# A change to a kernel

A Trainium2 kernel in raw Bass. Each change is traced through the code before it is run; then its result is given, and at the end why.

## The inputs

From the reference program:

~~~python
D_MODEL = 1024
BATCH = 1
SEQ = 256
DEPTH = 1
RET_HEADS = 8
RET_DK = 64
RET_DV = 128
DN_HEADS = 8
DN_DK = 128
DN_DV = 128
CHUNK = 128
SHORT_CONV = 4
FFN_CONV = 3
D_FF = 2816
ROPE_BASE = 10000.0
EPS = 1e-6
GN_EPS = 1e-5
RET_QK = RET_HEADS * RET_DK
RET_V = RET_HEADS * RET_DV
DN_QK = DN_HEADS * DN_DK
DN_V = DN_HEADS * DN_DV
SPLITS = (RET_QK, RET_QK, RET_V, RET_V, DN_QK, DN_QK, DN_V, DN_V, DN_HEADS, DN_HEADS, D_MODEL, D_MODEL)
D_IN = sum(SPLITS)
DN_CONV_CH = 2 * DN_QK + DN_V
DEPTH_2 = 2
N_META = 16
N_MIXERS = 2
EXPAND = 2
D_INNER = EXPAND * D_MODEL
RMS_EPS = 1e-6
N_RWKV_LAYERS = (DEPTH_2 + 1) // 2
N_MLA_LAYERS = DEPTH_2 // 2
RWKV_HEAD = 64
RWKV_HEADS = D_INNER // RWKV_HEAD
DECAY_LORA = 64
AAA_LORA = 64
RWKV_WIDTHS = (D_INNER, D_INNER, D_INNER, D_INNER, DECAY_LORA, AAA_LORA)
N_LERP = len(RWKV_WIDTHS)
RWKV_IN = sum(RWKV_WIDTHS)
GN_EPS_2 = 64e-5
MLA_HEADS = 16
QK_NOPE = 128
QK_ROPE = 64
V_HEAD = 128
Q_LORA = 512
KV_LORA = 256
Q_BLOCK = 128
def setup_inputs(seed=0):
    out = dict(first_inputs(seed))
    for name, value in second_inputs(seed + 1).items():
        if name != "x":
            out[name + "_2"] = value
    return out
def setup_inputs(seed=0):
    import zlib
    import numpy as np
    out = dict(_drawn_inputs(seed))
    spreads = {}
    factors = {'ffn_conv_b': 3.617,
     'rwkv_k_k_2': 3.21,
     'rwkv_ln_w_2': 2.977,
     'mla_q_norm_2': 5.043,
     'mla_kv_norm_2': 3.786,
     'rwkv_ln_b_2': 3.705}
    for name, (base, spread) in spreads.items():
        noise = np.random.default_rng([zlib.crc32(name.encode()), seed]).standard_normal(out[name].shape)
        drawn = base * np.exp(spread * noise) if base else spread * noise
        out[name] = __import__('jax').numpy.asarray(drawn.astype(out[name].dtype))
    for name, factor in factors.items():
        out[name] = (out[name] * factor).astype(out[name].dtype)
    return out
~~~

## The kernel

This version passes the check below. Parts that the changes do not touch are left out, as marked.

~~~python
from contextlib import ExitStack
import numpy as np
import concourse.bass as bass
from concourse import mybir
F32 = mybir.dt.float32
F32R = mybir.dt.float32r
ALU = mybir.AluOpType
ACT = mybir.ActivationFunctionType
AX_X = mybir.AxisListType.X
P = 128
D = 1024
DT = D // P
T1 = 256
# ... lines 14 to 17 left out
DFF = 2816
FT = DFF // P
# ... lines 20 to 25 left out
AH = 16
LEVELS = 7
# ... lines 28 to 32 left out
SCORES = META + CH + T2
SQUARES = 6 * DT + 2 + 4
# ... lines 35 to 40 stand in the diff
CB = 16
UB = 8
HALVES = 3
SLOTS = 6
# ... lines 45 to 52 left out
def weight_order():
# ... lines 54 to 71 left out
    for m in range(FT):
        order += outs("w_up", 0, [m], DT) + outs("w_up", DFF, [m], DT)
    order += outs("w_down", 0, range(8), FT)
# ... lines 75 to 152 left out
def ring_slots():
# ... lines 154 to 157 left out
    last = [max((d for d in range(c) if slots[d] == s), default=None) for c, s in enumerate(slots)]
    return slots, times, last
SLOT, TIMES, REPLACES = ring_slots()
# ... lines 161 to 229 left out
def build(nc, xT, metaT, wstream, vecs, consts, decays, wdbda, wlora, gains, out):
    ctx = ExitStack()
    with ctx:
        def sb(name, shape):
            return ctx.enter_context(nc.sbuf_tensor(name, shape, F32))
        sems = {}
        def S(name):
            if name not in sems:
                sems[name] = ctx.enter_context(nc.semaphore(name))
            return sems[name]
# ... lines 240 to 245 left out
        sd = sb("sd", [P, T2])
        rs = sb("rs", [P, T2])
        with ExitStack() as over_arena:
            arena = over_arena.enter_context(nc.sbuf_tensor("arena", [P, ARENA], F32))
            ring = over_arena.enter_context(nc.sbuf_tensor("ring", [P, SLOTS * CB * P], F32))
        def part(name, shape, dtype=F32R):
            return over_arena.enter_context(nc.sbuf_tensor(name, shape, dtype))
        with ExitStack() as over_arena:
            part("up_to_qk", [P, AT_QK], F32)
            in_hi = part("in_hi", [P, DT, T1])
            part("up_to_scores", [P, AT_SCORES - AT_QK - DT * T1], F32)
            w_lo1 = part("w_lo1", [P, HALVES, UB * P])
            part("up_to_cols", [P, AT_COLS - AT_SCORES - HALVES * UB * P], F32)
# ... lines 259 to 264 stand in the diff
            prod_hi, prod_lo = part("prod_hi", [P, FT, T1]), part("prod_lo", [P, FT, T1])
        with ExitStack() as over_arena:
            part("up_to_w_hi3", [P, W_HI_RW + HALVES * UB * P], F32)
            cqn_hi, cqn_lo = part("cqn_hi", [P, 4, T1]), part("cqn_lo", [P, 4, T1])
            ckvn_hi, ckvn_lo = part("ckvn_hi", [P, 2, T2]), part("ckvn_lo", [P, 2, T2])
            vg_hi, vg_lo = part("vg_hi", [P, DT, T2]), part("vg_lo", [P, DT, T2])
            om_hi = part("om_hi", [P, AH, T1])
            gain_post = part("gain_post", [P, D], F32)
        with ExitStack() as over_arena:
            part("up_to_om", [P, AT_OM], F32)
            om_lo = part("om_lo", [P, AH, T1])
        with ExitStack() as over_arena:
            x_lo, x_hi = part("x_lo", [P, 3, DT, T2]), part("x_hi", [P, 3, DT, T2])
            xg_hi = part("xg_hi", [P, DT, T2])
            part("up_to_w_hi", [P, W_HI_RW - 7 * DT * T2], F32)
            w_hi_rw = part("w_hi_rw", [P, HALVES, UB * P])
            part("up_to_xg_lo", [P, XG_LO - W_HI_RW - HALVES * UB * P], F32)
            xg_lo = part("xg_lo", [P, DT, T2])
            part("up_to_ring", [P, ARENA - XG_LO - DT * T2], F32)
            ring_lo = part("ring_lo", [P, SLOTS * CB * P])
        taken = [0]
        def area(at, *dims, of=None):
            n = int(np.prod(dims))
            assert at + n <= ARENA, (at, n)
            v = (arena if of is None else of)[:, at:at + n]
# ... lines 290 to 295 left out
            taken[0] = at + n
            return v
        raw = area(0, 24, T1 + 3)
        dz, gr, gd = area(0, 8, T1), area(2048, 8, T1), area(4096, 8, T1)
        conv = area(6216, 24, T1)
# ... lines 301 to 313 left out
        rows = area(taken[0], 6, T1)
# ... lines 315 to 319 left out
        base = 6216 + 6144 + 2048
# ... lines 321 to 409 left out
        atanh = sd[:, 0:T1]
# ... lines 411 to 420 left out
        def V(name, t, rows_=P):
            return vec[0:rows_, VOFF[name] + t:VOFF[name] + t + 1]
# ... lines 423 to 445 left out
        starts = np.cumsum([0] + outputs)
        assert starts[-1] == NBLOCKS, (starts[-1], NBLOCKS)
# ... lines 448 to 457 stand in the diff
        unit_start += [rw_block + (i + 1) * UB for i in range(GATES_FIRST, PAIRS + 3 * PAIRS)]
        rw_pairs, rw_end = ffn_end + PAIRS - GATES_WHOLE, len(unit_start)
        assert rw_block % CB == 0 and HALF_RING[0] * CB > rw_block and rw_end % 2 == 0
        head_block = NBLOCKS - 8 * IT - 4 * UB * (AH // 2)
        mla_block = head_block - (DT + 4 * DT + 4 * UB)
        unit_start += list(range(mla_block, NBLOCKS, UB))
        head_unit = rw_end + (head_block - mla_block) // UB
        out_unit = len(unit_start) - 8 * IT // UB
        assert head_block % CB == 0 and ffn_end % 2 == 0 and mla_block % UB == 0
        unit_at = {b: i for i, b in enumerate(unit_start)}
        def units_ahead(block):
            return min(rw_end + max(block - mla_block, 0) // UB + HALVES, len(unit_start))
        def down_units(b):
            return min(up_units + 3 + FT * (b + 1) // UB, ffn_end)
        def ends_output(i):
            end = unit_start[i] + UB
            return int(np.searchsorted(starts, end)) if end in starts else None
        def unit_used(i):
            if end_of_unit[i] is not None:
                return S("proj_done"), end_of_unit[i]
            return S("unit_used"), sum(1 for n in range(i + 1) if end_of_unit[n] is None)
        end_of_unit = [ends_output(i) for i in range(len(unit_start))]
        def ring_at(b):
            return SLOT[b // CB] * CB * P + b % CB * P
        def wait_loaded(engine, c):
            engine.wait_ge(loaded[SLOT[c]], 16 * TIMES[c])
        def unit(i):
            at = ring_at(unit_start[i])
# ... lines 486 to 491 stand in the diff
            whole, hi, lo, c = unit(i)
            wait_loaded(engine, c)
            engine.wait_ge(S("w_hi_ready"), i + 1)
            ops.tensor_tensor(lo, whole, hi.bitcast(F32), ALU.subtract).then_inc(S(signal), 1)
        @block.sync
        def _(sp):
# ... lines 498 to 501 left out
            for c in range(NCHUNKS):
                last = REPLACES[c]
                if c == HALF_RING[1]:
                    sp.wait_ge(S("rw_pair_done"), PAIRS)
                    sp.dma_start(gain_post[:, :], gains).then_inc(S("vec_loaded"), 16)
                if last is not None and last * CB in unit_at and unit_at[last * CB] < ffn_end:
                    sp.wait_ge(S("w_lo_even"), unit_at[last * CB] // 2 + 1)
                    sp.wait_ge(S("w_lo_odd"), unit_at[last * CB] // 2 + 1)
                elif last is not None:
                    sp.wait_ge(S("proj_done"), last_reader[last])
                sp.dma_start(ring[:, SLOT[c] * CB * P:(SLOT[c] + 1) * CB * P], wstream[c])\
                  .then_inc(loaded[SLOT[c]], 16)
                if c in (16, 384 // CB + SLOTS):
# ... lines 515 to 531 left out
        def _(pe):
# ... lines 533 to 535 left out
            def weights(width=1):
                b = blk[0]
                c = b // CB
# ... lines 539 to 541 left out
                at = ring_at(b)
                blk[0] += width
                return ring[:, at:at + width * P]
# ... lines 545 to 550 left out
            def project(rhs, kt, T, signal=None, base=0):
                b = free_bank()
                for k in range(kt):
                    if signal is not None:
                        pe.wait_ge(S(signal), base + k + 1)
                    ins = nc.tensor.matmul(b[:, 0:T], weights(), rhs(k), start=k == 0, stop=k == kt - 1)
                ins.then_inc(S("proj_done"), 1)
            def project_split(x_hi, x_lo, kt, signal=None, base=0, T=T1):
                b = free_bank()
                for k in range(kt):
                    j = (blk[0] - unit_start[0]) % UB
                    i = unit_at[blk[0] - j]
                    if j == 0:
                        pe.wait_ge(S(("w_lo_even", "w_lo_odd")[i % 2]), i // 2 + 1)
                    blk[0] += 1
                    if signal is not None:
                        pe.wait_ge(S(signal), base + k + 1)
                    hi, lo = [x[:, j * P:(j + 1) * P] for x in unit(i)[1:3]]
                    nc.tensor.matmul(b[:, 0:T], hi, x_hi[:, k, :], start=k == 0, stop=False)
                    nc.tensor.matmul(b[:, 0:T], hi, x_lo[:, k, :], start=False, stop=False)
                    ins = nc.tensor.matmul(b[:, 0:T], lo, x_hi[:, k, :], start=False, stop=k == kt - 1)
                    if j == UB - 1 and k != kt - 1:
                        ins.then_inc(S("unit_used"), 1)
                ins.then_inc(S("proj_done"), 1)
# ... lines 575 to 647 left out
            for g in range(4):
# ... lines 649 to 654 left out
                pe.wait_ge(S("ret_sq"), g + 1)
                if g >= 2:
# ... lines 657 to 663 stand in the diff
            ins.then_inc(S("cols_done"), 1)
            ret_fill("cols")
# ... lines 666 to 684 left out
            def dn_begin(g):
                hs = (2 * g, 2 * g + 1)
                for i, hd in enumerate(hs):
                    nc.tensor.matmul(bank[2][:, i * T1:(i + 1) * T1], sel[0:8, hd, :], rows[0:8, 2, :], start=True, stop=True)
                for i, hd in enumerate(hs):
                    ins = nc.tensor.matmul(bank[3][:, i * T1:(i + 1) * T1], sel[0:8, hd, :], rows[0:8, 0, :], start=True, stop=True)
                ins.then_inc(S("dn_bcast"), 1)
                for m, hd, t in dn_tiles(g):
                    ins = nc.tensor.matmul(bank[4][:, m * P:(m + 1) * P], conv[:, hd, t], conv[:, hd, t], start=True, stop=True)
# ... lines 694 to 696 left out
            def dn_grams(g):
                for m, hd, t in dn_tiles(g):
                    nc.tensor.matmul(bank[5][:, m * P:(m + 1) * P], conv[:, hd, t], conv[:, 8 + hd, t], start=True, stop=True)
                for m, hd, t in dn_tiles(g):
                    nc.tensor.transpose(bank[6][:, m * P:(m + 1) * P], conv[:, 16 + hd, t], C("ident"))
# ... lines 702 to 772 left out
            pe.wait_ge(S("dn_gated"), 3)
            first_two = [free_bank(), free_bank()]
            for ks in (range(6), range(6, DT)):
                if ks[0] == 6:
                    pe.wait_ge(S("dn_gated"), 4)
                for m in range(2):
                    for k in ks:
# ... lines 780 to 789 stand in the diff
            for k in range(DT):
                if k == DT - 2:
# ... lines 792 to 796 left out
            for m in range(1, UP_EARLY):
                project(lambda k: hg[:, k, :], DT, T1)
            for m in range(UP_EARLY, 2 * FT):
                project_split(u_hi, u_lo, DT, "u_lo_ready" if m == UP_EARLY else None, DT)
            for m in range(DT):
                project_split(prod_hi, prod_lo, FT, None if m else "prod_split")
# ... lines 803 to 833 left out
            def fill(upto):
                while filled[0] < upto:
# ... lines 836 to 842 left out
                    elif q == 0 and j == R_V:
                        pe.wait_ge(S("prod_split"), FT + k + 1)
# ... lines 845 to 879 left out
            def grams(p, c):
# ... lines 881 to 883 left out
                at = 256 if c == 0 else 0
# ... lines 885 to 890 left out
            def turned_grams(p):
                for c in (1, 2, 0):
                    t0, n = RCH[c]
                    at = (320, 0, P)[c]
# ... lines 895 to 1149 left out
            def project_out(first, last):
                for n in range(first, last):
# ... lines 1152 to 1170 left out
                    ins.then_inc(S("unit_used" if end_of_unit[i] is None else "proj_done"), 1)
# ... lines 1172 to 1202 left out
        def _(act):
            taken_n = [0]
# ... lines 1205 to 1210 left out
            def take(out, func=ACT.Copy, rows_=slice(0, P), n=T1, **kw):
                i = taken_n[0]
                taken_n[0] += 1
# ... lines 1214 to 1218 left out
            def norm_root(T, width):
                norm_n[0] += 1
                act.wait_ge(S("norm_sum"), norm_n[0])
                nc.scalar.activation(sd[:, 0:T], bank[2][:, 0:T], ACT.Sqrt, bias=eps_col(0), scale=1.0 / width)\
                    .then_inc(S("norm_sd"), 1)
            def norm_of_h(base, T):
                for t in range(DT):
                    if base is not None:
                        act.wait_ge(S("h_tile"), base + t + 1)
# ... lines 1228 to 1230 left out
            def split_hi(upto):
                while split[0] < min(upto, len(unit_start)):
                    i = split[0]
                    split[0] += 1
                    whole, hi, _, c = unit(i)
                    wait_loaded(act, c)
                    if i >= HALVES:
                        act.wait_ge(*unit_used(i - HALVES))
                    nc.scalar.activation(hi, whole, ACT.Copy).then_inc(S("w_hi_ready"), 1)
            def root_table():
                nc.scalar.activation(eps_col(3), eps_col(0), ACT.Sqrt)
            def take_for_sum(outs, base):
# ... lines 1243 to 1257 stand in the diff
                taken_n[0] += 1
                if b is None:
# ... lines 1260 to 1265 left out
            nc.scalar.activation(sd[:, 0:1], raw[:, 0, 0:1], ACT.Sqrt)
# ... lines 1267 to 1277 left out
            split_hi(HALVES)
            act.wait_ge(S("vec_loaded"), 16)
            act.wait_ge(S("con_loaded"), 16)
            for b in range(2, 8):
                if b >= 4:
                    split_hi(b - 4 + HALVES)
                take(qkraw[:, b, :])
            for g in range(2):
                for t in range(2):
                    take(vtok[:, t, g * 512:(g + 1) * 512], n=512)
                if g == 0:
                    split_hi(4 + HALVES)
            def take_conv(b):
                i = taken_n[0]
                taken_n[0] += 1
                act.wait_ge(S("proj_done"), i + 1)
                nc.scalar.activation(raw[:, b, 3:], bank[i % 2][:, 0:T1], ACT.Copy)
                w = V("dn_conv_w", 72 + CONV_FROM[b // 8] + b % 8)
                nc.scalar.activation(conv[:, b, :], bank[i % 2][:, 0:T1], ACT.Copy, scale=w).then_inc(S("proj_taken"), 1)
            def conv_silu(s):
                act.wait_ge(S("conv_done"), s + 1)
                nc.scalar.activation(conv[:, 8 * s:8 * s + 8, :], conv[:, 8 * s:8 * s + 8, :], ACT.Silu)\
                    .then_inc(S("conv_silu"), 1)
            act.wait_ge(S("raw_zeroed"), 1)
            for b in range(24):
                split_hi(4 + b + HALVES)
# ... lines 1304 to 1306 left out
            split_hi(28 + HALVES)
            conv_silu(0)
            conv_silu(1)
            for b in range(8):
                take(rgate[:, b, :])
                split_hi(min(28 + 1 + b + HALVES, first_units))
                if b == 0:
# ... lines 1314 to 1324 stand in the diff
                    b = ret_took[0]
                    take((dz, gr)[b // 8][:, b % 8, :])
                    ret_took[0] += 1
            for hd in range(H1):
# ... lines 1329 to 1331 left out
                if hd == 2:
                    act.wait_ge(S("proj_taken"), 44)
# ... lines 1334 to 1342 stand in the diff
                ret_take(f"c{g}")
                act.wait_ge(S("ret_var"), g + 1)
# ... lines 1345 to 1351 left out
            for n in range(8):
                if n == 0:
                    nc.scalar.activation(sq2, conv[:, 0:2, :].rearrange("p a b -> p (a b)"), ACT.Square).then_inc(S("l2_sq"), 1)
# ... lines 1355 to 1361 left out
                if n < 7:
                    nc.scalar.activation(sq2, conv[:, 2 * n + 2:2 * n + 4, :].rearrange("p a b -> p (a b)"), ACT.Square)\
                        .then_inc(S("l2_sq"), 1)
                else:
                    act.wait_ge(S("proj_taken"), taken_n[0])
# ... lines 1367 to 1386 left out
                                               scale=cols[:, 40 + hd:41 + hd])
                ins.then_inc(S("dn_toks"), 1)
# ... lines 1389 to 1394 stand in the diff
                nc.scalar.activation(Em, Em, ACT.Exp).then_inc(S("dn_exp"), 1)
                for i in range(2):
                    ins = nc.scalar.activation(eg[:, i, :], bank[2][:, i * T1 + P:(i + 1) * T1], ACT.Exp)
# ... lines 1398 to 1405 left out
                for l in range(1, LEVELS):
                    act.wait_ge(S("dn_t"), 6 * g + l)
                    nc.scalar.activation(Td, bank[3][:, 0:2 * P].rearrange("p (a b) -> p a b", a=2), ACT.Copy).then_inc(S("dn_t_taken"), 1)
                    if l == LEVELS - 1:
# ... lines 1410 to 1412 left out
                    ins.then_inc(S("dn_even"), 1)
                    if l + 1 < LEVELS:
# ... lines 1415 to 1420 stand in the diff
                nc.scalar.activation(vn0, bank[2][:, 256:512], ACT.Copy).then_inc(S("dn_wv_taken"), 1)
                dn_take(dn_fill_end(g, "wv"))
# ... lines 1423 to 1428 left out
                act.wait_ge(S("dn_o"), g + 1)
                nc.scalar.activation(sq2, bank[5][:, :], ACT.Square).then_inc(S("dn_o_sq"), 1)
# ... lines 1431 to 1438 stand in the diff
                take(up[:, b, 2:])
                if b < 2:
# ... lines 1441 to 1446 left out
            def take_up(m, j):
                i = taken_n[0]
                taken_n[0] += 1
# ... lines 1450 to 1452 left out
                nc.scalar.activation(upc[:, s, :], bank[i % 2][:, 0:T1], ACT.Identity, scale=V("ffn_conv_w", 2 * 44 + j * FT + m),
                                     bias=V("ffn_conv_b", j * FT + m)).then_inc(S("proj_taken"), 1)
            def round_prod(m):
                act.wait_ge(S("ffn_prod"), m + 1)
# ... lines 1457 to 1463 stand in the diff
                act.wait_ge(S("ffn_prod"), m - 1)
                take_up(m, 0)
                if m == 2:
                    up_silu(1)
                split_hi(n + 4)
# ... lines 1469 to 1472 left out
            split_hi(up_units + 3)
            up_silu(FT - 1)
            round_prod(FT - 1)
            root_table()
            for b in range(DT):
                split_hi(down_units(b))
# ... lines 1479 to 1484 left out
                nc.scalar.activation(sqw[:, b, META:], h[:, b, META:], ACT.Square, scale=V("g_final", b)).then_inc(S("norm_sq"), 1)
# ... lines 1486 to 1488 left out
            nc.scalar.activation(sd[:, META:], bank[3][:, META:T2], ACT.Sqrt, bias=eps_col(4), scale=1.0 / D)
            nc.scalar.activation(sd[:, 0:META], bank[3][:, 0:META], ACT.Sqrt, bias=eps_col(0), scale=1.0 / D).then_inc(S("norm_sd"), 1)
# ... lines 1491 to 1497 left out
            split_hi(ffn_end + 1)
# ... lines 1499 to 1513 left out
            for g in range(PAIRS):
                if g == GATES_FIRST:
                    act.wait_ge(S("proj_done"), taken_n[0] + 1)
# ... lines 1517 to 1528 left out
            def square_key(q):
                act.wait_ge(S("proj_taken"), taken_n[0] - (q > 0))
                nc.scalar.activation(kk2, gin[:, q % 2, 2, :], ACT.Square, scale=V("rwkv_k_k_2", q)).then_inc(S("rw_kk2"), 1)
# ... lines 1532 to 1563 left out
            def exponentials(q):
# ... lines 1565 to 1568 left out
                nc.scalar.activation(Wp, dd, ACT.Exp, scale=-DECAY_C).then_inc(S("rw_w"), 1)
# ... lines 1570 to 1691 left out
            for t in range(0, DT, 2):
                act.wait_ge(S("h_tile"), 3 * DT + t + 2)
                for i in (t, t + 1):
                    nc.scalar.activation(vg[:, i, :], h[:, i, :], ACT.Copy, scale=V("norm_pre_2", 8 + i)).then_inc(S("hg_ready"), 1)
# ... lines 1696 to 1797 left out
            for half in range(2):
                act.wait_ge(S("proj_done"), first_out + 4 * half + 4)
                for t in range(2):
                    if t:
                        act.wait_ge(S("proj_taken"), taken_n[0] + 2 * half + 1)
# ... lines 1803 to 1814 left out
        def _(dve):
# ... lines 1816 to 1822 left out
            def norm(outs, srcs, gains, T, signal, **kw):
# ... lines 1824 to 1826 left out
                for o, s, g in zip(outs, srcs, gains):
                    ins = V_.scalar_tensor_tensor(out=o, in0=s, scalar=g, in1=rs[:, 0:T], op0=ALU.mult, op1=ALU.mult)
                    if signal is not None:
                        ins.then_inc(S(signal), 1)
                if signal is None:
# ... lines 1832 to 1835 left out
            for t in range(DT):
                V_.tensor_scalar(xm[:, t, :], h[:, t, META:], V("g_mix", t), None, ALU.mult).then_inc(S("hg_ready"), 1)
            norm([u[:, t, 0:T1] for t in range(DT)], [h[:, t, META:] for t in range(DT)],
                 [V("g_mix", t) for t in range(DT)], T1, "u_tile")
            evens = [0]
            def split_even(upto):
                while 2 * evens[0] < min(upto, len(unit_start)):
                    split_lo(dve, V_, 2 * evens[0], "w_lo_even")
                    evens[0] += 1
            both = [first_units]
            def split_both(upto):
                while both[0] < upto:
                    split_lo(dve, V_, both[0], ("w_lo_even", "w_lo_odd")[both[0] % 2])
                    both[0] += 1
            for t in range(DT):
                dve.wait_ge(S("u_tile"), t + 1)
                dve.wait_ge(S("u_hi_ready"), t + 1)
                V_.tensor_tensor(in_lo[:, t, :], u[:, t, 0:T1], in_hi[:, t, :].bitcast(F32), ALU.subtract).then_inc(S("u_lo_ready"), 1)
# ... lines 1854 to 1863 left out
                ins = V_.tensor_tensor(qkraw[:, 2 * g:2 * g + 2, :], bank[3 + g][:, :].rearrange("p (a b) -> p a b", a=2),
                                       over(sin_rs if g < 2 else sinb, 2), ALU.mult)
# ... lines 1866 to 1878 stand in the diff
                for c in range(2):
                    t = slice(c * CH, (c + 1) * CH)
# ... lines 1881 to 1887 stand in the diff
                dve.wait_ge(S("proj_taken"), 12 + 8 * (s + 1))
                for n, tap in enumerate((0, 1, 2)):
                    if s < 2 or n == 0:
                        split_even(min(ahead + 2 * n + 2, first_units))
                    elif n == 2:
                        split_even(first_units - 2)
                        rows_abs()
                        split_even(first_units)
                    for b in range(8):
                        w = V("dn_conv_w", tap * 24 + first + b)
                        src, dst = raw[:, 8 * s + b, tap:tap + T1], conv[:, 8 * s + b, :]
# ... lines 1899 to 1902 left out
            for hd in range(H1):
# ... lines 1904 to 1907 left out
                V_.tensor_tensor(sT[:, hd % 2, 0:256], bank[3 + hd % 2][:, 0:256], decay[hd], ALU.mult)
                V_.tensor_tensor(sT[:, hd % 2, 256:384], bank[3 + hd % 2][:, 256:384], decay[hd][:, 0:128], ALU.mult)\
# ... lines 1910 to 1918 stand in the diff
                link(V_.reciprocal(rn, rn))
                for i in range(2):
                    hd = 2 * g + i
                    ins = V_.scalar_tensor_tensor(out=ro[:, hd, :], in0=bank[7 - 3 * (g % 2)][:, i * T1:(i + 1) * T1],
                                                  scalar=V("ret_norm_g", hd), in1=rn[:, i * T1:(i + 1) * T1], op0=ALU.mult, op1=ALU.mult)
# ... lines 1924 to 1927 left out
            for s, sc in ((0, 1.0), (1, float(DN_SCALE))):
                for g in range(4):
# ... lines 1930 to 1933 left out
                    cc = conv[:, 8 * s + 2 * g:8 * s + 2 * g + 2, :]
# ... lines 1935 to 1943 left out
            def dn_scale(g, i):
                dve.wait_ge(S("dn_inv"), 4 * g + 4)
                V_.scalar_tensor_tensor(out=conv[:, 16 + 2 * g + i, :], in0=bank[5][:, i * T1:(i + 1) * T1], scalar=V("dn_norm_g", 0),
                                        in1=rn2[:, i * T1:(i + 1) * T1], op0=ALU.mult, op1=ALU.mult).then_inc(S("dn_out"), 1)
            def dn_gate(g):
                dve.wait_ge(S("dn_out"), 2 * g + 2)
                if g == 0:
# ... lines 1951 to 1956 stand in the diff
                    dve.wait_ge(S("dn_e_ready"), g)
                for i in range(2):
                    hd = 2 * g + i
                    for c in range(2):
                        ins = V_.tensor_scalar(Em[:, 2 * i + c, :], bank[2][:, i * T1 + c * P:i * T1 + (c + 1) * P],
                                               cols[:, 16 + 8 * c + hd:17 + 8 * c + hd], 0.0, ALU.subtract, ALU.min)
# ... lines 1963 to 1971 left out
                for l in range(1, LEVELS):
# ... lines 1973 to 1984 left out
                    elif l == 6:
                        dve.wait_ge(S("dn_exp"), 2 * g + 2)
                        V_.tensor_tensor(qd, conv[:, 8 + 2 * g:10 + 2 * g, CH:], eg, ALU.mult).then_inc(S("dn_e_ready"), 1)
                    dve.wait_ge(S("dn_delta"), 6 * g + l)
                    odd, delta = Upd[l % 2][:, 1], bank[4][:, 0:2 * P].rearrange("p (g n) -> p g n", g=4)
                    if l == LEVELS - 1:
                        ins = V_.tensor_tensor(Ud[:, :, 64:], odd, delta, ALU.subtract)
                    else:
                        ins = V_.tensor_tensor(after(Upd[(l + 1) % 2], l, 1), halves(odd, l), halves(delta, l), ALU.subtract)
                    ins.then_inc(S("dn_step"), 1)
                    if g >= 1 and l <= 2:
                        dn_inverse(g - 1, 2 * l - 1)
                    elif g >= 1 and l == 3:
# ... lines 1998 to 2008 stand in the diff
            for b in range(8):
                dve.wait_ge(S("proj_done"), 68 + 8 + b + 1)
# ... lines 2011 to 2020 stand in the diff
                        dve.wait_ge(S("norm_sq"), 2 * DT + 2 * b + 2)
                        link(V_.tensor_tensor(sq[:, 0, 0:T1], sq[:, 0, 0:T1], sq[:, b, 0:T1], ALU.add))
# ... lines 2023 to 2029 left out
                if base:
# ... lines 2031 to 2034 left out
            def add_eps(t):
                ins = V_.scalar_tensor_tensor(out=sqw[:, t, META:], in0=sq[:, t, 0:T1], scalar=float(EPS), in1=sqw[:, t, META:],
                                              op0=ALU.mult, op1=ALU.add)
                if t:
# ... lines 2039 to 2045 stand in the diff
                dve.wait_ge(S("u_tile"), DT + t + 1)
                dve.wait_ge(S("u_hi_ready"), DT + t + 1)
                V_.tensor_tensor(u_lo[:, t, :], u[:, t, 0:T1], u_hi[:, t, :].bitcast(F32), ALU.subtract).then_inc(S("u_lo_ready"), 1)
            def lower_prod(m):
# ... lines 2050 to 2056 stand in the diff
                    dve.wait_ge(S("upc_ready"), m)
                    s = 2 * ((m - 1) % 2)
# ... lines 2059 to 2061 left out
                if m < FT:
                    split_both(n + 4)
                    dve.wait_ge(S("proj_taken"), 92 + 2 * m + 2)
                    s = 2 * (m % 2)
                    if 2 * m < UP_EARLY:
                        link(V_.tensor_tensor(up[:, s:s + 2, 2:], up[:, s:s + 2, 2:], over(rs[:, 0:T1], 2), ALU.mult))
                        for j in range(2):
                            ins = V_.tensor_scalar(upc[:, s + j, :], up[:, s + j, 2:], V("ffn_conv_w", 2 * 44 + j * FT + m),
                                                   V("ffn_conv_b", j * FT + m), ALU.mult, ALU.add)
                        link(ins)
                    for tap in range(2):
                        for j in range(2):
                            w = V("ffn_conv_w", tap * 44 + j * FT + m)
# ... lines 2075 to 2079 left out
            lower_prod(FT - 1)
            n0 = 92 + 2 * FT
# ... lines 2082 to 2089 left out
            link(V_.reciprocal(rs[:, :], sd[:, :]))
# ... lines 2091 to 2102 left out
            def lower_x(out, whole, hi, n):
                dve.wait_ge(S("u_hi_ready"), 2 * DT + n)
                V_.tensor_tensor(out, whole, hi.bitcast(F32), ALU.subtract).then_inc(S("u_lo_ready"), 1)
# ... lines 2106 to 2187 left out
            def feats_decay(q):
                sg = gin[:, q % 2, 0, :]
                V_.tensor_tensor(fcol[:, q % 3], cs[:, META - 1:META + CH:CH], mids, ALU.add)
                V_.tensor_tensor(dd, cs, sg, ALU.subtract).then_inc(S("rw_cs"), 1)
# ... lines 2192 to 2326 left out
            def lower_rows(lo_, full, hi, n):
                dve.wait_ge(S("mla_hi"), n)
                V_.tensor_tensor(lo_, full, hi.bitcast(F32), ALU.subtract).then_inc(S("mla_lo"), 1)
# ... lines 2330 to 2418 left out
            last = AH // 2 - 1
            gate_taken = [first_head + 5 + 7 * (hd // 2) + (1 if hd % 2 == 0 else 7 if hd // 2 < last else 2) for hd in range(AH)]
            def lower_out(hd):
                dve.wait_ge(S("mla_hi"), 2 + 4 + DT + hd + 1)
                V_.tensor_tensor(om_lo[:, hd, :], om[:, hd, :], om_hi[:, hd, :].bitcast(F32), ALU.subtract).then_inc(S("mla_lo"), 1)
# ... lines 2424 to 2485 left out
        def _(pool):
# ... lines 2487 to 2495 left out
            pool.wait_ge(S("proj_done"), 92 + 2 * FT + DT)
# ... lines 2497 to 2513 left out
def kernel(**inputs):
# ... lines 2515 to 2519 left out
    for b, (w, r0, pieces) in enumerate(weight_order()):
        at = 0
# ... lines 2522 to 2556 left out
~~~

## The check

Each version is built for the chip and then run in the instruction-level simulator with its race detector on. The run must end, and the outputs must be finite and agree with the reference within bounds. A version can fail by a data race, a semaphore race, a deadlock, NaN or inf, wrong values, a read of memory that it has not written, or a refusal by the build. The simulator fills memory that was never written with NaN and refuses most reads of bytes that still belong to an earlier tile.

## Change 1, to the kernel above

~~~diff
--- before.py
+++ after.py
@@ -35,6 +35,7 @@
 ARENA = 31872
 AT_QK, AT_SCORES, AT_COLS = 14408, 20552, 26184
 AT_OM = 9824
+AT_W_MIX = 27224
 UP_EARLY = 4
 FFN_END = 2064 + (FT + DT) * T1
 W_HI_RW, XG_LO = 15888, 25904
@@ -259,6 +260,15 @@
             in_lo = part("in_lo", [P, DT, T1])
             w_hi1 = part("w_hi1", [P, HALVES, UB * P])
         with ExitStack() as over_arena:
+            part("up_to_merged", [P, AT_QK], F32)
+            mg_hi, mg_lo = part("mg_hi", [P, DT, T1]), part("mg_lo", [P, DT, T1])
+            dn_hi = part("dn_hi", [P, DT, T1])
+            part("up_to_w_hi_mix", [P, AT_W_MIX - AT_SCORES], F32)
+            w_hi_mix = part("w_hi_mix", [P, HALVES, UB * P])
+        with ExitStack() as over_arena:
+            part("up_to_dn_lo", [P, 6216], F32)
+            dn_lo = part("dn_lo", [P, DT, T1])
+        with ExitStack() as over_arena:
             part("arena_start", [P, FFN_END], F32)
             w_hi2, w_lo2 = part("w_hi2", [P, HALVES, UB * P]), part("w_lo2", [P, HALVES, UB * P])
             u_hi, u_lo = part("u_hi", [P, DT, T1]), part("u_lo", [P, DT, T1])
@@ -448,10 +458,12 @@
         last_reader = [int(np.searchsorted(starts, min((c + 1) * CB, NBLOCKS), side="left")) for c in range(NCHUNKS)]
         unit_start = list(range(4 * DT, 64, UB)) + list(range(128, 384, UB))
         first_units = len(unit_start)
+        unit_start += list(range(int(starts[78]), int(starts[92]), UB))
+        mix_end = len(unit_start)
         ffn_block = int(starts[92])
         ffn_units = ((2 * FT - UP_EARLY) * DT + DT * FT) // UB
         unit_start += [ffn_block + (UP_EARLY + i) * UB for i in range(ffn_units)]
-        up_units = first_units + 2 * FT - UP_EARLY
+        up_units = mix_end + 2 * FT - UP_EARLY
         ffn_end = len(unit_start)
         rw_block = ffn_block + (UP_EARLY + ffn_units) * UB
         unit_start += [rw_block + i * UB for i in range(GATES_WHOLE, GATES_FIRST)]
@@ -486,6 +498,8 @@
             whole = ring[:, at:at + UB * P]
             if i >= ffn_end:
                 return whole, w_hi_rw[:, i % HALVES, :], ring_lo[:, at:at + UB * P], unit_start[i] // CB
+            if first_units <= i < mix_end:
+                return whole, w_hi_mix[:, i % HALVES, :], ring_lo[:, at:at + UB * P], unit_start[i] // CB
             hi, lo = (w_hi1, w_lo1) if i < first_units else (w_hi2, w_lo2)
             return whole, hi[:, i % HALVES, :], lo[:, i % HALVES, :], unit_start[i] // CB
         def split_lo(engine, ops, i, signal):
@@ -657,7 +671,7 @@
                     pe.wait_ge(S("ret_sd"), g - 1)
                 nc.tensor.matmul(bank[2 + 4 * (g % 2)][:, :], C("mean128"), sq2, start=True, stop=True).then_inc(S("ret_var"), 1)
                 ret_fill(f"v{g}")
-            pe.wait_ge(S("rows_ready"), 1)
+            pe.wait_ge(S("rows_by_dve"), 3)
             for j, (r, c) in enumerate(((0, 0), (0, 1), (2, 0), (2, 1), (3, 0), (4, 1))):
                 ins = nc.tensor.matmul(bank[3][:, 8 * j:8 * j + 8], rows[0:8, r, c * CH:(c + 1) * CH], C("ident", 8, 8),
                                        start=True, stop=True)
@@ -780,10 +794,11 @@
                         ins = nc.tensor.matmul(first_two[m][:, 0:T1], weights(), conv[:, 16 + k, :], start=k == 0, stop=k == DT - 1)
                     if ks[0] == 6:
                         ins.then_inc(S("proj_done"), 1)
+            pe.wait_ge(S("mix_lo_ready"), 4)
             for _m in range(6):
-                project(lambda k: conv[:, 16 + k, :], DT, T1)
+                project_split(dn_hi, dn_lo, DT)
             for m in range(DT):
-                project(lambda k: gr[:, k, :], DT, T1, None if m else "merged")
+                project_split(mg_hi, mg_lo, DT, None if m else "mix_lo_ready", 4)
                 if m >= 2:
                     sum_tile(m - 2, DT, T1)
             b = free_bank()
@@ -1243,15 +1258,14 @@
                 root_table()
                 for b in range(DT + 1):
                     if b < DT:
-                        if base:
-                            split_hi(down_units(b))
+                        split_hi(down_units(b) if base else min(first_units + 6 + b + HALVES, mix_end))
                         take(outs[:, b, :])
                     if b >= 1:
                         act.wait_ge(S("h_tile"), base + b)
                         norm_square(h[:, b - 1, META:], b - 1, T1)
                         nc.scalar.activation(hg[:, b - 1, :], h[:, b - 1, META:], ACT.Copy, scale=V("g_ffn", b - 1))\
                             .then_inc(S("hg_ready"), 1)
-                split_hi(first_units + 2)
+                split_hi(mix_end + 2)
                 norm_root(T1, D)
             def take_and_square(out, slot, b=None, T=T2, **kw):
                 i = taken_n[0]
@@ -1314,11 +1328,11 @@
                     act.wait_ge(S("dbda_done"), 1)
                     nc.scalar.activation(rows[0:8, 0, :], bank[2][32:40, 0:T1], ACT.Sigmoid)
                     nc.scalar.activation(rows[0:8, 1, :], bank[2][0:8, 0:T1], ACT.Identity, bias=V("dt_bias", 0, 8))\
-                        .then_inc(S("row_y"), 1)
-            act.wait_ge(S("row_abs"), 1)
+                        .then_inc(S("rows_by_act"), 1)
+            act.wait_ge(S("rows_by_dve"), 1)
             link(nc.scalar.activation(rows[0:8, 5, :], rows[0:8, 5, :], ACT.Exp))
             nc.scalar.activation(rows[0:8, 5, :], rows[0:8, 5, :], ACT.Ln, bias=1.0)
-            nc.scalar.activation(sd[0:8, 0:1], V("a_log", 0, 8), ACT.Exp).then_inc(S("row_ln"), 1)
+            nc.scalar.activation(sd[0:8, 0:1], V("a_log", 0, 8), ACT.Exp).then_inc(S("rows_by_act"), 1)
             ret_took = [0]
             def ret_take(slot):
                 while (ret_took[0] + 1) * DT <= ret_fill_end(slot):
@@ -1334,9 +1348,9 @@
                     nc.scalar.activation(rgate, rgate, ACT.Silu).then_inc(S("conv_silu"), 1)
                 elif hd == 4:
                     conv_silu(2)
-            act.wait_ge(S("rows_g"), 1)
+            act.wait_ge(S("rows_by_dve"), 2)
             nc.scalar.activation(rows[0:8, 3, 0:CH], rows[0:8, 3, 0:CH], ACT.Exp)
-            nc.scalar.activation(rows[0:8, 4, :], rows[0:8, 2, :], ACT.Exp).then_inc(S("rows_exp"), 1)
+            nc.scalar.activation(rows[0:8, 4, :], rows[0:8, 2, :], ACT.Exp).then_inc(S("rows_by_act"), 1)
             for g in range(4):
                 act.wait_ge(S("ret_centered"), g + 1)
                 nc.scalar.activation(sq2, bank[7 - 3 * (g % 2)][:, :], ACT.Square).then_inc(S("ret_sq"), 1)
@@ -1389,6 +1403,9 @@
             def dn_pack(g, l):
                 nc.scalar.activation(A2dp[:, l % 2].rearrange("p m (b s) -> p m b s", s=1 << l), parts(A2d, l, 0), ACT.Copy)\
                     .then_inc(S("dn_packed"), 1)
+            def round_dn(g):
+                act.wait_ge(S("dn_gated"), g + 1)
+                nc.scalar.activation(dn_hi[:, 2 * g:2 * g + 2, :], conv[:, 16 + 2 * g:18 + 2 * g, :], ACT.Copy).then_inc(S("mix_hi_ready"), 1)
             act.wait_ge(S("cols_taken"), 1)
             for g in range(4):
                 act.wait_ge(S("dn_diff"), g + 1)
@@ -1415,6 +1432,10 @@
                         dn_pack(g, l + 1)
                     if l == 5:
                         dn_tokens(g)
+                    if g == 3 and l <= HALVES:
+                        split_hi(first_units + l)
+                    if g >= 1 and l == 5:
+                        round_dn(g - 1)
                     dn_take(dn_fill_end(g, f"delta{l}"))
                 act.wait_ge(S("dn_wv"), g + 1)
                 nc.scalar.activation(w1T, bank[2][:, 0:256], ACT.Copy)
@@ -1431,8 +1452,12 @@
             dn_root(3)
             nc.scalar.activation(gr, gr, ACT.Sigmoid)
             nc.scalar.activation(gd, gd, ACT.Sigmoid).then_inc(S("gates_ready"), 1)
-            taken_n[0] += 8
-            act.wait_ge(S("merged"), 8)
+            round_dn(3)
+            for b in range(8):
+                taken_n[0] += 1
+                split_hi(first_units + max(b - 2, 0) + HALVES)
+                act.wait_ge(S("merged"), b + 1)
+                nc.scalar.activation(mg_hi[:, b, :], gr[:, b, :], ACT.Copy).then_inc(S("mix_hi_ready"), 1)
             take_for_sum(conv, 0)
             act.wait_ge(S("up_zeroed"), 1)
             for b in range(UP_EARLY):
@@ -1457,7 +1482,7 @@
                 nc.scalar.activation(prod_hi[:, m, :], prod[:, m, :], ACT.Copy).then_inc(S("prod_hi_ready"), 1)
             up_silu(0)
             for m in range(2, FT):
-                n = first_units + 2 * m - UP_EARLY
+                n = mix_end + 2 * m - UP_EARLY
                 split_hi(n + 3)
                 if m > 2:
                     up_silu(m - 1)
@@ -1866,13 +1891,13 @@
             link(ins)
             V_.tensor_tensor(qk, qk, qkraw, ALU.add).then_inc(S("qk_ready"), 1)
             def rows_abs():
-                dve.wait_ge(S("row_y"), 1)
+                dve.wait_ge(S("rows_by_act"), 1)
                 link(V_.tensor_scalar(rows[0:8, 5, :], rows[0:8, 1, :], -1.0, None, ALU.mult))
                 link(V_.tensor_tensor(rows[0:8, 5, :], rows[0:8, 5, :], rows[0:8, 1, :], ALU.min))
-                V_.tensor_scalar(rows[0:8, 1, :], rows[0:8, 1, :], 0.0, None, ALU.max).then_inc(S("row_abs"), 1)
+                V_.tensor_scalar(rows[0:8, 1, :], rows[0:8, 1, :], 0.0, None, ALU.max).then_inc(S("rows_by_dve"), 1)
             def rows_decay():
-                dve.wait_ge(S("row_ln"), 1)
-                dve.wait_ge(S("row_abs"), 1)
+                dve.wait_ge(S("rows_by_act"), 2)
+                dve.wait_ge(S("rows_by_dve"), 1)
                 link(V_.tensor_tensor(rows[0:8, 1, :], rows[0:8, 1, :], rows[0:8, 5, :], ALU.add))
                 link(V_.tensor_scalar(rows[0:8, 1, :], rows[0:8, 1, :], sd[0:8, 0:1], -1.0, ALU.mult, ALU.mult))
                 link(V_.memset(rows[0:8, 5, :], 1.0))
@@ -1881,7 +1906,7 @@
                     ins = V_.tensor_tensor_scan(rows[0:8, 2, t], rows[0:8, 5, t], rows[0:8, 1, t], 0.0, ALU.mult, ALU.add)
                 link(ins)
                 V_.tensor_scalar(rows[0:8, 3, 0:CH], rows[0:8, 2, 0:CH], rows[0:8, 2, CH - 1:CH], -1.0, ALU.subtract, ALU.mult)\
-                    .then_inc(S("rows_g"), 1)
+                    .then_inc(S("rows_by_dve"), 1)
             for s, first in enumerate(CONV_FROM):
                 ahead = 4 + 8 * (s + 1) + 2
                 split_even(ahead)
@@ -1910,9 +1935,9 @@
                     .then_inc(S("ret_decayed"), 1)
                 if hd == 3:
                     rows_decay()
-            dve.wait_ge(S("rows_exp"), 1)
+            dve.wait_ge(S("rows_by_act"), 3)
             V_.scalar_tensor_tensor(out=rows[0:8, 4, :], in0=rows[0:8, 4, :], scalar=-1.0, in1=rows[0:8, 0, :],
-                                    op0=ALU.mult, op1=ALU.mult).then_inc(S("rows_ready"), 1)
+                                    op0=ALU.mult, op1=ALU.mult).then_inc(S("rows_by_dve"), 1)
             for g in range(4):
                 dve.wait_ge(S("ret_sd"), g + 1)
                 rn = (rn2, rn2b)[g % 2]
@@ -1951,6 +1976,10 @@
                     dve.wait_ge(S("dz_ready"), 1)
                 z = conv[:, 16 + 2 * g:18 + 2 * g, :]
                 V_.tensor_tensor(z, z, dz[:, 2 * g:2 * g + 2, :], ALU.mult).then_inc(S("dn_gated"), 1)
+            def lower_dn(g):
+                dve.wait_ge(S("mix_hi_ready"), g + 1)
+                V_.tensor_tensor(dn_lo[:, 2 * g:2 * g + 2, :], conv[:, 16 + 2 * g:18 + 2 * g, :],
+                                 dn_hi[:, 2 * g:2 * g + 2, :].bitcast(F32), ALU.subtract).then_inc(S("mix_lo_ready"), 1)
             for g in range(4):
                 dve.wait_ge(S("dn_bcast"), g + 1)
                 if g >= 1:
@@ -1998,11 +2027,17 @@
                         dn_scale(g - 1, 1)
                     elif l == 4:
                         link(V_.tensor_tensor(Em, Em, over(C("causal"), 4), ALU.mult))
+                    if g >= 1 and l == LEVELS - 1:
+                        lower_dn(g - 1)
+                    if g == 3 and l in (3, 5):
+                        split_both(first_units + (l - 1) // 2)
             for quarter in range(4):
                 dn_inverse(3, quarter)
             for i in range(2):
                 dn_scale(3, i)
             dn_gate(3)
+            split_both(first_units + 3)
+            lower_dn(3)
             dve.wait_ge(S("gates_ready"), 1)
             V_.tensor_tensor(gr, gr, u[:, :, 0:T1], ALU.mult)
             dve.wait_ge(S("proj_taken"), 68 + 8)
@@ -2011,10 +2046,12 @@
                 V_.tensor_tensor(gd[:, b, :], gd[:, b, :], bank[b % 2][:, 0:T1], ALU.mult).then_inc(S("proj_taken"), 1)
                 dve.wait_ge(S("proj_taken"), 68 + 8 + b + 1)
                 V_.tensor_tensor(gr[:, b, :], gr[:, b, :], gd[:, b, :], ALU.add).then_inc(S("merged"), 1)
+                split_both(first_units + max(b - 2, 0) + HALVES)
+                dve.wait_ge(S("mix_hi_ready"), 4 + b + 1)
+                V_.tensor_tensor(mg_lo[:, b, :], gr[:, b, :], mg_hi[:, b, :].bitcast(F32), ALU.subtract).then_inc(S("mix_lo_ready"), 1)
             def add_to_h(outs, first, base):
                 for b in range(DT):
-                    if base:
-                        split_both(down_units(b))
+                    split_both(down_units(b) if base else min(first_units + 6 + b + HALVES, mix_end))
                     dve.wait_ge(S("proj_taken"), first + b + 1)
                     V_.tensor_tensor(h[:, b, META:], h[:, b, META:], outs[:, b, :], ALU.add).then_inc(S("h_tile"), 1)
                     if base and 1 <= b < DT - 1:
@@ -2039,7 +2076,7 @@
                     ins.then_inc(S("norm_mix"), 1)
             V_.memset(up[:, :, 0:2], 0.0).then_inc(S("up_zeroed"), 1)
             add_to_h(conv, 68 + 16, 0)
-            split_both(first_units + 2)
+            split_both(mix_end + 2)
             norm([u[:, t, 0:T1] for t in range(DT)], [h[:, t, META:] for t in range(DT)],
                  [V("g_ffn", t) for t in range(DT)], T1, "u_tile")
             for t in range(DT):
@@ -2050,7 +2087,7 @@
                 dve.wait_ge(S("prod_hi_ready"), m + 1)
                 V_.tensor_tensor(prod_lo[:, m, :], prod[:, m, :], prod_hi[:, m, :].bitcast(F32), ALU.subtract).then_inc(S("prod_split"), 1)
             for m in range(FT + 1):
-                n = first_units + 2 * m - UP_EARLY
+                n = mix_end + 2 * m - UP_EARLY
                 split_both(n + 3)
                 if m >= 1:
                     dve.wait_ge(S("up_silu"), m)
~~~

### Trace

1. Hunks in order.
   - New `AT_W_MIX = 27224`. New parts `mg_hi`, `mg_lo`, `dn_hi`, `w_hi_mix` and `dn_lo` alias the arena.
   - Units from `starts[78]` to `starts[92]` are inserted, with `mix_end`. `unit()` puts their lo part in `ring_lo`.
   - PE waits `rows_by_dve` >= 3. Outputs 78 to 91 become `project_split`, gated by `mix_lo_ready`.
   - ScalarE: split_hi targets shift, row semaphores are renamed, `round_dn` is added, and `mg_hi` copies are added after `merged`.
   - VectorE: rows semaphores renamed, `lower_dn`, `split_both` and `mg_lo` added, targets shifted to `mix_end`.
   - Not changed: the sync loop that refills the ring.

2. Arena offsets. `mg_hi` 14408..16456, `mg_lo` ..18504, `dn_hi` ..20552, which equals AT_SCORES. The filler is 27224-20552 = 6672, and `w_hi_mix` is 27224..30296, below 31872. `dn_lo` is 6216..8264, which is `conv[:, 0:8]`. The builds fit. Part of what else lives in 14408..20552 and 27224..30296 is in left-out area lines, so only the printed aliases can be tested.

3. Does `dn_lo` overwrite keys that are still needed? `lower_dn(g-1)` writes conv tiles 2(g-1) and 2(g-1)+1. `dn_begin(g)` reads `conv[:, hd, t]` for hd 2g and 2g+1. `lower_dn(g-1)` waits on `mix_hi_ready` g, which follows `dn_gated` g, which follows the scaled output of group g-1. The printed key reads of that group feed that output. For g=1 the write hits tiles 0 and 1 while PE works on tiles 2 and 3. The suspicion closes on the printed readers.

4. Row semaphores. `rows_by_act`: 1 after dt_bias, 2 after Exp of a_log, 3 after rows 4. All three come from ScalarE. `rows_by_dve`: 1 in `rows_abs`, 2 in `rows_decay`, 3 after the last product. All from VectorE. Waits are dve 1, act 1, dve 2 and 1, act 2, dve 3, pe 3. Each count has one meaning, and each increment needs the previous one consumed. Closed.

5. Unit numbers. The first list is 32..64 by 8 (4 units) and 128..384 by 8 (32 units), so `first_units` = 36. Outputs before 68 hold 576 blocks: 64 outputs of 8, and four vtok outputs that cover 64. So `starts[68]` = 576, `starts[76]` = 640, `starts[78]` = 656 and `starts[92]` = 768. That gives 14 units, 36 to 49, and `mix_end` = 50. 656 = 41*16, so the mix units fill chunks 41 to 47 exactly, two per chunk. The parity of `ffn_end` is kept, since 14 is even.

6. Can the new split_hi calls deadlock? At b=3, `split_hi(40)` handles unit 39 and waits for unit 36, which ends output 78, so `proj_done` 79. PE reaches output 78 after `mix_lo_ready` 4, given by `lower_dn(3)` before the merge loop, and after its bank is freed by `proj_taken` 77, given by VectorE at b=0. At b=7, unit 43 waits for unit 40, `proj_done` 83, which needs bank releases up to b=5. In `take_for_sum` b=0, `split_hi(45)` waits for unit 41, `proj_done` 84, needing `proj_taken` 82. No cycle appears. The fill schedule inside group 3 is left out.

7. `mix_lo_ready`: 4 from `lower_dn`, then one per b. `project_split(..., "mix_lo_ready", 4)` waits 4+k+1, and VectorE increments in order. `mix_hi_ready` uses 4 then 4+b+1 likewise. `mg_hi[:, b]` is written by ScalarE after `merged` b+1, and `mg_lo` after that. These operands are written before they are read.

8. Where is the lo half of a mix unit? `unit()` returns `ring_lo[:, at:at + UB * P]`. `ring_lo` is preceded by parts that total ARENA: 7*DT*T2 + (W_HI_RW - 7*DT*T2) + 3072 + (XG_LO - W_HI_RW - 3072) + DT*T2 + (ARENA - XG_LO - DT*T2) = ARENA. The ring follows the arena, so `ring_lo` is the ring itself. `split_lo` therefore replaces the weights in place, and the PE later reads `lo` from the ring slot.

9. When may that slot be refilled? The sync loop has:
   `if last is not None and last * CB in unit_at and unit_at[last * CB] < ffn_end:` then `sp.wait_ge(S("w_lo_even"), unit_at[last * CB] // 2 + 1)` and the same for `w_lo_odd`. Otherwise it waits `proj_done` for `last_reader[last]`.
   The first branch is right for the old units below `ffn_end`: their lo goes to `w_lo1` or `w_lo2`, so once the lo is computed the ring bytes are dead. Units at or above `ffn_end` keep lo in the ring and take the `proj_done` branch.

10. Which branch do mix chunks take? Chunk 41: 41*16 = 656 is in `unit_at` with value 36, below `ffn_end`. The refill waits only `w_lo_even` >= 19 and `w_lo_odd` >= 19, which units 36 and 37 supply at their `split_lo`. VectorE does these inside group 3, at l=3 and l=5, through `split_both(37)` and `split_both(38)`. The PE reads of units 36 and 37 come in outputs 78 and 79, after `mix_lo_ready` 4. That is later.

11. Does anything else hold the DMA back? With six slots, chunk 47 replaces chunk 41 (the special half-ring lines act only past `rw_block`; the slot function is partly left out, but six slots and in-order reuse follow from the printed constants). SP issues chunk 46 first, which replaces chunk 40: block 656 gives `last_reader` = 78, so it waits `proj_done` 78. That covers outputs 76 and 77 but not 78. Chunk 47 then needs only the two w_lo counts already reached. Its DMA writes the slot while the PE reads `lo` of unit 36 and then of unit 37. No semaphore from output 78 or 79 reaches SP before that DMA.

12. A middle trip: chunk 50 replaces 44, units 42 and 43, waiting w_lo counts 22. Units 42 and 43 are used by outputs 84 and 85, and again only the subtraction is awaited. Chunk 53 replaces 47, units 48 and 49, count 25, and the reads of outputs 90 and 91 are likewise unprotected. The same gap holds for all seven chunks. The Trainium skill says DMA and engines use separate SBUF ports and that unsynchronised access to the same memory is a real hazard, so nothing in the hardware orders them.

13. Is `w_hi_mix` reused safely? `split_hi` waits `unit_used(i - HALVES)`, and each mix unit ends an output of 8 blocks, so it waits `proj_done`. That holds for hi only and does not hold SP back until the refilled mix chunk's own readers are done.

14. Weighing. The hi slots, row counts and `dn_lo` close on printed lines. The refill of chunk 41's slot against PE reads of in-place lo has no ordering on any schedule, and the race detector looks for exactly that. Damaged values could follow, but the unordered pair should be reported first. The forecast is a data race on the ring.

Verdict before the run: it fails with a data race (chance of passing: 4 in 100).

### Result

The version failed with a data race.

~~~text
RaceCondition: Single-core race (core 0)
READ(ring_lo) without proper synchronization with prior op WRITE(ring) that updates weights_loaded5 to 128, but this READ only waited on weights_loaded5 >= 112. The prior op is SDMA packets on HWDGE queue of SP (qSPDynamicHW) engines 0,1,2,3,4,5,6,7,8,9,10,11,12,13,14,15 (#55 on engine 0).
Prior Instruction I-169 :  SP DMACopy wait:S[w_lo_odd]>=19 out=[dt.float32@ring_set+10240:[[12288, 128], [1, 2048]]] in=[dt.float32@wstream_set+12320768:[[2048, 128], [1, 2048]]] queue=qSPDynamicHW mode=Copy oob_is_err=True cce_op=AluOpType.bypass single_packet=False ant_dge_precooked=True  update:S[weights_loaded5]+=16
Current Instruction I-2386 :  PE Matmult out=[dt.float32@bank0_set:[[512, 128], [1, 256]]] in=[dt.float32r@dn_hi_set:[[2048, 128], [1, 256]], dt.float32r@ring_lo_set+10240:[[12288, 128], [1, 128]]] start_tensor_calc=False stop_tensor_calc=False tile_size=(128, 128) tile_position=(0, 0) 
~~~

## Trying a fix

Steps 9 to 11 found this fault. `weights_loaded5` at 112 is chunk 41, at 128 chunk 47; I-169 waits only `w_lo_odd` >= 19 before overwriting the `ring_lo` half that output 78 reads. Mix chunks need the `proj_done` branch, for all seven.

~~~diff
--- before.py
+++ after.py
@@ -519,5 +519,6 @@
                     sp.wait_ge(S("rw_pair_done"), PAIRS)
                     sp.dma_start(gain_post[:, :], gains).then_inc(S("vec_loaded"), 16)
-                if last is not None and last * CB in unit_at and unit_at[last * CB] < ffn_end:
+                if last is not None and last * CB in unit_at and unit_at[last * CB] < ffn_end \
+                        and not first_units <= unit_at[last * CB] < mix_end:
                     sp.wait_ge(S("w_lo_even"), unit_at[last * CB] // 2 + 1)
                     sp.wait_ge(S("w_lo_odd"), unit_at[last * CB] // 2 + 1)
~~~

Chunk 47 now waits `proj_done` >= 80, after both readers of chunk 41; chunks 48 to 53 wait 82 to 92 likewise. Unit 48 is split only in `take_for_sum`, past output 80, and unit 50 needs `proj_done` 86, so no cycle appears. A second fault may be hidden: `mg_hi`, `mg_lo`, `dn_hi` and `w_hi_mix` share arena bytes with areas that are left out. That is the main remaining risk, and it is moderate. Chance of passing: 80 in 100.

The patched version passed the check.

The patched version passed, so the race on the ring is gone and no second fault shows; it was not run on a chip. The patch cures the fault. It gives up the overlap of seven refills with the outputs that read their slots.

## Why change 1 failed

The rule comes from the code and the message: a ring slot may be refilled only after its last reader. Before the change the same blocks were read by plain matmuls through `weights()`, and their chunks were not in `unit_at`, so the refill took the `proj_done` branch. Giving them unit numbers below `ffn_end` took that protection away. A chip could be harmed too: the Trainium skill's architecture overview calls unsynchronised access to the same memory a real hazard, and new weights could serve as lo (not run).

The trace in hindsight. Steps 8 to 11 decided it. One step is false. Step 6 says unit 40's `proj_done` 83 "needs bank releases up to b=5"; output 82 reuses the bank of output 80, so `proj_taken` 81, given at b=4, is enough. The absence of a cycle still holds.

The message settles step 11's doubt about the left-out slot function for chunks 41 and 47, both in slot 5. Steps 2, 3 and 6 rested partly on left-out lines (other areas, other readers, the fill schedule, `free_bank`). The patched version keeps those layouts and splits and clears the check, so the check found no fault there.

To carry over. When a split's lo half is put in place in a ring slot, check that the refill waits for the matmuls that read it and not only for the subtraction; a range test such as `< ffn_end` may silently include units inserted below it.
